# A change to a kernel

A Trainium2 kernel in raw Bass. Each change is traced through the code before it is run; then its result is given, and at the end why.

## The inputs

From the reference program:

~~~python
D_MODEL = 1024
BATCH = 1
SEQ = 128
DEPTH = 2
DEC_BATCH = 1
DEC_SEQ = 256
PAST_LEN = 128
GRID_W = 64
EPS = 1e-6
NEG_INF = -1e30
N_HEADS = 8
N_KV_HEADS = 2
GQA_GROUP = N_HEADS // N_KV_HEADS
HEAD_DIM = 64
ATTN_WIDTH = N_HEADS * HEAD_DIM
KV_WIDTH = N_KV_HEADS * HEAD_DIM
WINDOW = 128
BLOCK = 128
ROPE_THETA = 10000.0
SSD_HEADS = 8
SSD_HEADDIM = 64
SSD_WIDTH = SSD_HEADS * SSD_HEADDIM
SSD_GROUPS = 2
D_STATE = 64
BC_WIDTH = SSD_GROUPS * D_STATE
D_CONV = 5
CHUNK = 128
XBC_WIDTH = SSD_WIDTH + 2 * BC_WIDTH
MIX_WIDTH = ATTN_WIDTH + SSD_WIDTH
IN_WIDTH = ATTN_WIDTH + 2 * KV_WIDTH + XBC_WIDTH + SSD_WIDTH + 2 * SSD_HEADS
N_EXPERTS = 16
N_EXPERT_GROUPS = 4
EXPERTS_PER_GROUP = N_EXPERTS // N_EXPERT_GROUPS
TOP_K = 2
D_FF = 256
kernel_name = 'hybrid_diffusion_ssd_swa_moe_step'
~~~

The reference program's inputs, by name, type and shape:

~~~text
x_prompt: float32 [1, 128, 1024]
x_sample: float32 [1, 256, 1024]
cache_k: float32 [1, 2, 128, 2, 64]
cache_v: float32 [1, 2, 128, 2, 64]
state_ssm: float32 [1, 2, 2, 8, 64, 64]
c: float32 [1, 1024]
c_ctx: float32 [1024]
norm1_w: float32 [2, 1024]
norm2_w: float32 [2, 1024]
final_norm_w: float32 [1024]
w_ada: float32 [2, 1024, 6144]
b_ada: float32 [2, 6144]
w_in: float32 [2, 1024, 2064]
conv_w: float32 [2, 5, 768]
conv_b: float32 [2, 768]
attn_sink: float32 [2, 8]
dt_bias: float32 [2, 2, 8]
a_log: float32 [2, 2, 8]
d_skip: float32 [2, 8]
ssd_norm_w: float32 [2, 512]
w_out: float32 [2, 1024, 1024]
w_router: float32 [1024, 16]
router_bias: float32 [16]
w_gate: float32 [2, 16, 1024, 256]
w_up: float32 [2, 16, 1024, 256]
w_down: float32 [2, 16, 256, 1024]
~~~

## The kernel

This version passes the check below. Parts that the changes do not touch are left out, as marked.

~~~python
import concourse.bass as bass
from concourse import mybir
from contextlib import ExitStack
import numpy as np
P = 128
DM = 1024
KT = DM // P
DEPTH = 2
NT = 3
H = 8
HD = 64
KVH = 2
# ... lines 13 to 23 left out
CAP = 128
MORE = -(-NT * P // CAP) - 1
SMALL = 18
# ... lines 27 to 50 left out
NEG = -1e30
SCALE = HD ** -0.5
def hybrid_step(nc, x_prompt, x_sample, cache_k, cache_v, state_ssm, c, c_ctx, norm1_w, norm2_w,
# ... lines 54 to 61 left out
    with ctx:
        def sb(name, *shape):
            return ctx.enter_context(nc.sbuf_tensor(name, [P, *shape], fp32))
        def sem(name):
            return ctx.enter_context(nc.semaphore(name))
# ... lines 67 to 69 left out
        mixed = xn
        acc = xn
        hT = sb("hT", KT, NT * P)
        probs = hT[:, :, :]
# ... lines 74 to 82 left out
        scT = conv[:, :, :].rearrange("p m w -> p (m w)")[:, 0:3 * 512].rearrange("p (n c) -> p n c", n=3)
        xs_tok = sb("xs_tok", NT, 512)
        b_tok = sb("b_tok", NT, P)
        ssd = hT[:, :, :].rearrange("p k c -> p (k c)")
        gm = ssd[:, 0:12 * P].rearrange("p (d t g c) -> p d t g c", d=2, t=NT, g=2)
# ... lines 88 to 91 left out
        work = sb("work", 4, 512)
# ... lines 93 to 100 left out
        ident = sb("ident", P)
# ... lines 102 to 108 left out
        rounds = ctx.enter_context(nc.sbuf_tensor("rounds", [P, DEPTH], i32))
# ... lines 110 to 124 left out
        vec = sb("vec", DEPTH, 16 + 16 + 8 + 8)
# ... lines 126 to 146 left out
        cs = sb("cs", 2, NT, H)
# ... lines 148 to 158 left out
        bank = [ctx.enter_context(nc.psum_tensor(f"bank{i}", [P, 512], fp32)) for i in range(8)]
        landed = [sem(f"landed{i}") for i in range(SLOTS)]
        s_rows, s_x, s_small, s_state = sem("rows_landed"), sem("x_landed"), sem("small_landed"), sem("state_landed")
# ... lines 162 to 165 left out
        s_prmT, s_prm, s_cT, s_a = sem("prm_transposed"), sem("prm_copied"), sem("c_silu"), sem("a_made")
# ... lines 167 to 176 left out
        s_sc, s_scc, s_nm, s_exp, s_es, s_ptr, s_pTc, s_pv, s_attn = (sem(n) for n in (
# ... lines 178 to 182 left out
        s_xdt, s_xw, s_st, s_stc, s_snx = (sem(n) for n in (
            "xdt_made", "xw_made", "state_mm", "state_copied", "state_next"))
        s_sto, s_stoc, s_yoff, s_cdec, s_seg, s_dexp, s_scm, s_y = (sem(n) for n in (
            "state_out_transposed", "state_out_copied", "yoff_mm", "decay_rows", "seg_made", "decay_exp",
            "decay_scores", "y_mm"))
        s_yv, s_yt, s_yp, s_gss, s_grs, s_ssd = (sem(n) for n in (
            "y_skip_made", "yoff_scaled", "y_summed", "gated_sumsq", "gated_rstd", "ssd_done"))
        s_dg, s_gb, s_gbc = sem("diag_made"), sem("gate_mm"), sem("gate_copied")
        s_mt, s_mA, s_mD, s_o, s_oc, s_x1 = (sem(n) for n in (
# ... lines 192 to 194 left out
        s_iota, s_sel, s_pos, s_posm, s_oh, s_idm, s_idx, s_yidx = (sem(n) for n in (
# ... lines 196 to 205 left out
        s_rounds, o_pass, o_step, o_rows, o_add, o_c, o_pos, o_sel, o_c0 = (sem(n) for n in (
# ... lines 207 to 214 left out
        def bc(v, w):
            return v.unsqueeze(2).broadcast_to([v.shape[0], v.shape[1], w])
        def rep(v, n):
            return v.unsqueeze(1).broadcast_to([v.shape[0], n, v.shape[1]])
        def heads(v, n=H):
            return v.rearrange("p (h c) -> p h c", h=n)
        def tile_at(t):
            return (0, 132, 260)[t]
        def grp(t):
            return min(t, 1)
        STATES = ((0, 0), (1, 0), (0, 1), (1, 2))
        YOFF_BANK = (3, 4)
# ... lines 227 to 232 stand in the diff
        onesP = one[:, 0:1].broadcast_to([P, P])
        F0, F1, F2, F3, F4 = 100, 450, 550, 650, 1000
        rows = lambda w: w.rearrange("l (k p) -> (l k) p", p=P)
        done_rounds = {}
        def overflow(eng, l, step, start=None, stop=None, end=None):
            eng.wait_ge(s_rounds, l + 1)
            more = eng.value_load(rounds[0:1, l:l + 1], min_val=0, max_val=MORE)
# ... lines 240 to 253 left out
        def _(sp):
# ... lines 255 to 266 left out
            def load(s, parts):
                for dst, src in parts:
# ... lines 269 to 291 left out
            for l in range(DEPTH):
# ... lines 293 to 323 left out
                def all_used(steps):
                    sp.wait_ge(o_dn, steps + 1)
                    sp.sem_inc(o_pass, 1)
# ... lines 327 to 334 left out
        def _(pool):
            n = [0]
            def step(ins):
                n[0] += 1
                ins.then_inc(s_pool, 1)
                pool.wait_ge(s_pool, n[0])
# ... lines 341 to 362 left out
            def norm_rstd(k):
                for t in range(NT):
                    pool.wait_ge(s_ss, NT * k + t + 1)
                    v = ss[:, k, t:t + 1]
                    step(pool.tensor_scalar(v, v, 1.0 / DM, EPS, ALU.mult, ALU.add))
                    pool.tensor_tensor(rstd[:, k, t:t + 1], v, epst[:, 0:1], ALU.pow).then_inc(s_rstd, 1)
            for l in range(DEPTH):
# ... lines 370 to 382 left out
                if l == 0:
                    pool.wait_ge(s_small, 16 * SMALL)
                for t in (1, 2):
                    pool.wait_ge(s_qc, NT * l + t + 1)
                    pool.wait_ge(s_kvc, NT * l + t + 1)
                    v = qkv[:, t, 0:640].rearrange("p (h d) -> p h d", d=HD)
                    o = rot[:, t - 1, :].rearrange("p (h d) -> p h d", d=HD)
                    x1, x2 = v[:, :, 0:FREQ], v[:, :, FREQ:HD]
                    co, si = (rep(rope[:, i, t - 1, :], 10) for i in range(2))
                    x2s, x2c = (work[:, 2 * (t - 1) + i, 0:320].rearrange("p (h d) -> p h d", d=FREQ)
                                for i in range(2))
                    pool.tensor_tensor(o[:, :, 0:FREQ], x1, co, ALU.mult)
                    pool.tensor_tensor(o[:, :, FREQ:HD], x1, si, ALU.mult)
                    pool.tensor_tensor(x2s, x2, si, ALU.mult)
                    step(pool.tensor_tensor(x2c, x2, co, ALU.mult))
                    pool.tensor_tensor(o[:, :, 0:FREQ], o[:, :, 0:FREQ], x2s, ALU.subtract)
                    pool.tensor_tensor(o[:, :, FREQ:HD], o[:, :, FREQ:HD], x2c, ALU.add).then_inc(s_rope, 1)
                pool.wait_ge(s_da, l + 1)
                for t in range(NT):
                    pool.wait_ge(s_xtc, 4 * l + t + 1)
                    for d in range(2):
                        last = pool.tensor_tensor(heads(xdt[:, d, t, :]), heads(xs_tok[:, t, :]),
                                                  bc(dt[:, d, t, :], HD), ALU.mult)
                last.then_inc(s_xdt, 1)
                pool.wait_ge(s_xdt, l + 1)
                pool.wait_ge(s_ecs, l + 1)
                for k, (d, t) in enumerate(STATES):
# ... lines 410 to 415 stand in the diff
                norm_rstd(2 * l + 1)
                pool.wait_ge(s_h, 16 * NT * (l + 1))
                for e in range(E):
                    pool.wait_ge(s_idx, 2 * l + (1 if e < 4 else 2))
# ... lines 420 to 426 left out
                def gather_again(e, q):
                    pool.wait_ge(o_idx, q + 1)
                    pool.sem_inc(o_pass, 1)
# ... lines 430 to 434 left out
                pool.wait_ge(s_yidx, l + 1)
# ... lines 436 to 442 left out
                def gather_results(k):
                    pool.wait_ge(o_yst, 16 * E * k + 16 * E)
                    pool.wait_ge(o_rows, k + 1)
                    for j in range(2 * NT):
                        pool.wait_ge(o_add, 2 * NT * k + j + 1)
                        pool.sem_inc(o_pass, 1)
# ... lines 449 to 452 left out
        def _(act):
            dma = act.dma_start
            act.sem_inc(s_yc, 2)
            for b in range(2):
                act.sem_inc(y_stored[b], 16)
# ... lines 458 to 464 left out
            act.activation(prm[:, 0:120], bank[0][:, 0:120], ACT.Copy).then_inc(s_prm, 1)
# ... lines 466 to 473 left out
            for l in range(DEPTH):
                small += [(wdt[:, l, :, :], w_in[l, :, DT0:IN_W].rearrange("(k p) n -> p k n", p=P)),
                          (vec[:, l, 0:16], dt_bias[l].rearrange("d h -> (d h)").partition_broadcast(P)),
                          (vec[:, l, 16:32], a_log[l].rearrange("d h -> (d h)").partition_broadcast(P)),
                          (vec[:, l, 32:40], d_skip[l].partition_broadcast(P)),
                          (vec[:, l, 40:48], attn_sink[l].partition_broadcast(P)),
                          (ckv[:, 0, l, :], cache_k[0, l].rearrange("s k d -> s (k d)")),
                          (ckv[:, 1, l, :], cache_v[0, l].rearrange("s k d -> s (k d)"))]
# ... lines 482 to 489 stand in the diff
                act.activation(ada_row(i)[0:n, :], bank[ADA_BANK][0:n, :], ACT.Copy).then_inc(s_row, 1)
            def sumsq(k):
                l = (k - 1) // 2
# ... lines 493 to 502 left out
            def modulated(k):
                l, w = k // 2, k % 2
                act.wait_ge(s_amod, k + 1)
                for kt in range(0, KT, 2):
                    act.wait_ge(s_tr, KT * k + kt + 1)
                    for g, (a, b) in enumerate(((0, P), (P, 3 * P))):
                        last = act.activation(hT[:, kt, a:b], bank[kt][:, a:b], ACT.Identity,
                                              bias=modT[:, l, 24 * w + kt, g:g + 1],
                                              scale=amod[:, k, kt, g:g + 1])
                    last.then_inc(s_hA, 1)
            def gate_copies(l, w):
                for k in range(4):
# ... lines 515 to 524 stand in the diff
                                   bank[t][:, :].rearrange("p (a j d) -> p a j d", a=2, d=HD),
                                   ACT.Copy).then_inc(s_qc, 1)
                act.wait_ge(s_zero, l + 1)
                for m in range(XM):
                    act.wait_ge(s_xbc, XM * l + m + 1)
                    b = bank[(6 + m) % 8]
                    act.activation(xpd[:, m, 2:2 + P], b[:, 0:P], ACT.Copy)
                    act.activation(xpd[:, m, 134:390], b[:, P:3 * P], ACT.Copy).then_inc(s_xbcc, 1)
                for t in range(NT):
                    act.wait_ge(s_z, NT * l + t + 1)
                    act.activation(mixed[:, t, 512:1024], bank[4 + t][:, :], ACT.Silu).then_inc(s_zc, 1)
# ... lines 536 to 541 left out
                for i in range(4):
                    act.wait_ge(s_qtr, 4 * l + i + 1)
                    dst = qT[:, i, :, :] if i < 3 else kT[:, :, :]
                    act.activation(dst.rearrange("p a b -> p (a b)"), bank[i][:, :],
                                   ACT.Copy).then_inc(s_qTc, 1)
                act.wait_ge(s_dt1, 2 * l + 1)
                act.activation(dtu[:, :, :, :], dtu[:, :, :, :], ACT.Exp, scale=-1.0).then_inc(s_dt2, 1)
                act.wait_ge(s_dt1, 2 * l + 2)
                act.activation(dtw[:, :, :, :], dtv[:, :, :, :], ACT.Ln).then_inc(s_dt2, 1)
                for t in range(NT):
                    nk = P if t == 0 else 3 * P
                    act.wait_ge(s_nm, NT * l + t + 1)
                    for h in range(H):
                        act.activation(probs[:, h, 0:nk], probs[:, h, 0:nk], ACT.Exp, scale=SCALE,
                                       bias=nm[:, t, h:h + 1], accum_out=rs[:, t, h:h + 1]).then_inc(s_exp, 1)
                    act.activation(es[:, t, :], es[:, t, :], ACT.Exp).then_inc(s_es, 1)
                act.wait_ge(s_attn, NT * (l + 1))
                dma(snw, ssd_norm_w[l].partition_broadcast(P)).then_inc(s_snw, 16)
                for i in range(4):
                    act.wait_ge(s_xtr, 5 * l + i + 1)
                    dst = xs_tok[:, i, :] if i < NT else b_tok[:, :, :].rearrange("p t c -> p (t c)")
                    act.activation(dst, bank[i][:, 0:512 if i < NT else NT * P], ACT.Copy).then_inc(s_xtc, 1)
                act.wait_ge(s_xtr, 5 * l + 5)
                act.activation(init_st[:, :, :].rearrange("p d c -> p (d c)"), bank[4][:, :],
                               ACT.Copy).then_inc(s_stc, 1)
                act.wait_ge(s_cs, l + 1)
                act.activation(ecs[:, :, :, :], cs[:, :, :, :], ACT.Exp)
                act.activation(etot[:, :, :, :], tot[:, :, :, :], ACT.Exp)
                act.activation(wend[:, :, :, :], wend[:, :, :, :], ACT.Exp).then_inc(s_ecs, 1)
                act.wait_ge(s_sto, l + 1)
                act.activation(st_out, bank[2][:, :], ACT.Copy).then_inc(s_stoc, 1)
                act.wait_ge(s_stoc, l + 1)
                for d in range(2):
                    for jj in range(2):
                        dma(new_state[0, l, d].rearrange("(g j hh) p n -> j (hh p) g n", g=2, j=2)[jj],
                            st_out.rearrange("p (d j g n) -> p d j g n", d=2, j=2, g=2)[:, d, jj]
                            ).then_inc(s_out, 16)
                for k in range(12):
                    act.wait_ge(s_seg, 12 * l + k + 1)
# ... lines 581 to 589 stand in the diff
                act.wait_ge(s_r, l + 1)
                act.activation(rt[:, 0, :, :].rearrange("p t e -> p (t e)"), bank[0][:, 0:NT * E], ACT.Exp,
                               scale=-1.0).then_inc(s_re, 1)
                for t in range(NT):
                    for hf in range(2):
                        act.wait_ge(s_bt, 6 * l + 2 * t + hf + 1)
                        act.activation(xn[:, t, hf * 512:(hf + 1) * 512], bank[1 + 2 * t + hf][:, :],
                                       ACT.Copy).then_inc(s_btc, 1)
# ... lines 598 to 602 left out
                def store(e, b, turn):
                    act.wait_ge(s_dn, e + (E * l + 1))
                    act.wait_ge(y_stored[b], 16 * turn + (16 * (E // 2) * l + 16))
                    for hf in range(2):
                        act.activation(y_rows[:, b, hf * 512:(hf + 1) * 512], bank[5 + hf][:, :],
                                       ACT.Copy).then_inc(s_yc, 1)
                    act.wait_ge(s_yc, 2 * e + (2 * E * l + 4))
                    dma(y_exp[bass.ds(e * CAP, CAP), :], y_rows[:, b, :]).then_inc(y_stored[b], 16)
# ... lines 611 to 621 left out
                act.wait_ge(s_yidx, l + 1)
                for t in range(NT):
                    act.wait_ge(combined[t], 32 * (l + 1))
                    act.activation(acc[:, t, :], acc[:, t, :], ACT.Copy, scale=wt[:, 1, t:t + 1]).then_inc(s_w1, 1)
                if l + 1 < DEPTH:
                    ada_rows(2 * l + 2)
                def results_read(k):
# ... lines 629 to 631 left out
                    act.sem_inc(o_pass, 1)
                def again(e, q):
# ... lines 634 to 636 left out
                    for hf in range(2):
                        act.activation(y_rows[:, 0, hf * 512:(hf + 1) * 512], bank[5 + hf][:, :],
                                       ACT.Copy).then_inc(o_yc, 1)
                    act.wait_ge(o_yc, 2 * q + 2)
                    dma(y_exp[bass.ds(e * CAP, CAP), :], y_rows[:, 0, :]).then_inc(o_yst, 16)
# ... lines 642 to 645 left out
        def _(dve):
            n = [0]
            def step(ins):
                n[0] += 1
                ins.then_inc(s_dve, 1)
                dve.wait_ge(s_dve, n[0])
            dve.sem_inc(o_add, 1)
            dve.wait_ge(s_iota, 1)
            iota = work[:, 3, :].bitcast(i32)
            dve.tensor_copy(slots_f[:, :], iota[:, 0:CAP])
            dve.tensor_copy(tok_id[:, :, 0], iota[:, CAP:CAP + 3])
            dve.tensor_copy(tok_id[:, :, 1], iota[:, CAP + 3:CAP + 6])
            dve.tensor_copy(e_row[:, :], iota[:, CAP + 6:CAP + 6 + E])
            dve.tensor_copy(tie[:, :], iota[:, 160:160 + E]).then_inc(s_iota, 1)
# ... lines 660 to 667 stand in the diff
                dve.wait_ge(s_rowT, i + 1)
                mod = modT[:, :, :, :].rearrange("p l b g -> p (l b) g")
                for blk in range(ADA_BLK):
                    ins = dve.tensor_tensor(
                        mod[:, a:b, :].rearrange("p (u k) g -> p u k g", k=ADA_BLK)[:, :, blk, :],
                        bank[ADA_BANK][:, 2 * n * blk:2 * n * (blk + 1)].rearrange("p (u g) -> p u g", g=2),
                        bc(bada[:, a:b].rearrange("p (u k) -> p u k", k=ADA_BLK)[:, :, blk], 2), ALU.add)
                ins.then_inc(s_mod, 1)
                dve.wait_ge(s_mod, i + 1)
                if i == 0:
                    dve.wait_ge(s_prm, 1)
                for k in range(2 * DEPTH):
                    l, w = k // 2, k % 2
                    if a < 48 * l + 24 * w + 16 <= b:
                        dve.scalar_tensor_tensor(
                            out=amod[:, k, :, :], in0=modT[:, l, 24 * w + 8:24 * w + 16, :], scalar=1.0,
                            in1=bc(prm[:, 16 * w + 8 * l:16 * w + 8 * l + 8], 2), op0=ALU.add, op1=ALU.mult
                        ).then_inc(s_amod, 1)
# ... lines 686 to 690 left out
            def modulated(k):
                l, w = k // 2, k % 2
                dve.wait_ge(s_amod, k + 1)
                for kt in range(1, KT, 2):
                    dve.wait_ge(s_tr, KT * k + kt + 1)
                    for g, (a, b) in enumerate(((0, P), (P, 3 * P))):
                        last = dve.tensor_scalar(hT[:, kt, a:b], bank[kt][:, a:b], amod[:, k, kt, g:g + 1],
                                                 modT[:, l, 24 * w + kt, g:g + 1], ALU.mult, ALU.add)
                    last.then_inc(s_hD, 1)
            def gate_diag(l, w, k):
                i = 8 * l + 4 * w + k
                if i:
                    dve.wait_ge(s_gb, i - 1 if k >= 2 else i)
                if w == 0 and k == 0:
                    dve.wait_ge(s_out, 16 * STORES * (l + 1))
# ... lines 706 to 715 stand in the diff
                    dve.tensor_tensor(dtr[:, :, t, :], bank[3 + t][:, 256:272].rearrange("p (d h) -> p d h", d=2),
                                      vec[:, l, 0:16].rearrange("p (d h) -> p d h", d=2), ALU.add
                                      ).then_inc(s_kvc, 1)
                dve.wait_ge(s_kvc, NT * (l + 1))
# ... lines 720 to 722 left out
                for m in range(XM):
                    dve.wait_ge(s_xbcc, XM * l + m + 1)
                    tap = lambda k: prm[:, 48 + 30 * l + 6 * k + m:49 + 30 * l + 6 * k + m]
                    bias = prm[:, 108 + 6 * l + m:109 + 6 * l + m]
                    step(dve.tensor_scalar(conv[:, m, :], xpd[:, m, 0:CONVW], tap(0), bias, ALU.mult, ALU.add))
                    for k in range(1, TAPS):
                        ins = dve.scalar_tensor_tensor(out=conv[:, m, :], in0=xpd[:, m, k:k + CONVW], scalar=tap(k),
                                                       in1=conv[:, m, :], op0=ALU.mult, op1=ALU.add)
# ... lines 731 to 734 left out
                dve.tensor_scalar(dtv[:, :, :, :], dtu[:, :, :, :], 1.0, None, ALU.add).then_inc(s_dt1, 1)
                dve.wait_ge(s_dt1, 2 * l + 2)
                step(dve.tensor_scalar(dt[:, :, :, :], dtv[:, :, :, :], 1.0, None, ALU.subtract))
                step(dve.tensor_tensor(dtu[:, :, :, :], dtu[:, :, :, :], dt[:, :, :, :], ALU.subtract))
# ... lines 739 to 741 left out
                step(dve.tensor_tensor(dtu[:, :, :, :], dtu[:, :, :, :], dtw[:, :, :, :], ALU.add))
                step(dve.scalar_tensor_tensor(out=flat(dt), in0=flat(dtr), scalar=0.0, in1=flat(dtu),
                                              op0=ALU.max, op1=ALU.add))
                for d in range(2):
                    ins = dve.tensor_tensor(da[:, d, :, :], dt[:, d, :, :],
                                            rep(vec[:, l, 16 + 8 * d:24 + 8 * d], NT), ALU.mult)
                ins.then_inc(s_da, 1)
                def masked(t, h):
# ... lines 750 to 752 left out
                    dve.tensor_tensor_reduce(out=probs[:, h, 0:nk], in0=bank[(8 * t + h) % 3][:, 0:nk],
                                             in1=amask[:, m0:m0 + nk // P, :].rearrange("p a b -> p (a b)"),
                                             scale=1.0, scalar=2 * NEG, op0=ALU.add, op1=ALU.max,
                                             accum_out=mx[:, t, h:h + 1]).then_inc(s_scc, 1)
                def maxima(t):
                    dve.wait_ge(s_scc, 24 * l + 8 * (t + 1))
                    step(dve.scalar_tensor_tensor(out=mx[:, t, :], in0=mx[:, t, :], scalar=SCALE,
                                                  in1=vec[:, l, 40:48], op0=ALU.mult, op1=ALU.max))
                    dve.tensor_tensor(es[:, t, :], vec[:, l, 40:48], mx[:, t, :], ALU.subtract)
                    dve.tensor_scalar(nm[:, t, :], mx[:, t, :], -1.0, None, ALU.mult).then_inc(s_nm, 1)
                for h in range(H):
                    masked(0, h)
                maxima(0)
                for t in range(NT):
                    nk = P if t == 0 else 3 * P
                    for h in range(H):
                        k = 24 * l + 8 * t + h
                        dve.wait_ge(s_ptr, k + 1)
                        if k >= 2:
                            dve.wait_ge(s_pv, k - 1)
                        dve.tensor_copy(pT[:, h % 2, 0:nk], bank[3 + h % 2][:, 0:nk]).then_inc(s_pTc, 1)
# ... lines 774 to 778 left out
                    step(dve.tensor_tensor(den[:, t, :], rs[:, t, :], es[:, t, :], ALU.add))
                    step(dve.reciprocal(den[:, t, :], den[:, t, :]))
                    dve.wait_ge(s_pv, 24 * l + 8 * (t + 1))
                    dve.tensor_tensor(heads(mixed[:, t, 0:512]), heads(bank[PV_BANK[t]][:, :]),
                                      bc(den[:, t, :], HD), ALU.mult).then_inc(s_attn, 1)
                dve.wait_ge(s_g, l + 1)
                dve.tensor_copy(flat(cs), bank[5][:, 0:48])
                step(dve.tensor_copy(flat(tot), bank[5][:, 48:96]))
                dve.tensor_tensor(wend[:, :, :, :], tot[:, :, :, :], cs[:, :, :, :], ALU.subtract).then_inc(s_cs, 1)
                for d in range(2):
                    for g in range(2):
                        ins = dve.tensor_tensor(gm[:, d, :, g, :], heads(g_psum(g), NT),
                                                rep(tri[:, d, :], NT), ALU.mult)
# ... lines 792 to 796 left out
                for d, t in STATES[2:]:
                    for g in range(2):
                        r = slice(g * HD, (g + 1) * HD)
                        ins = dve.tensor_tensor(heads(next_st[r, d, :], 4), heads(init_st[r, d, :], 4),
                                                bc(etot[r, d, t, 4 * g:4 * g + 4], HD), ALU.mult)
                step(ins)
                dve.wait_ge(s_st, 2 * l + 2)
                nx = next_st[:, :, :].rearrange("p d c -> p (d c)")
                dve.tensor_tensor(nx, nx, bank[1][:, :], ALU.add).then_inc(s_snx, 1)
                def seg(k):
                    t, g, d = k // 4, k // 2 % 2, k % 2
                    dve.wait_ge(s_cdec, 12 * l + k + 1)
# ... lines 809 to 828 stand in the diff
                        dve.wait_ge(s_yoff, 4 * l + 2 * t)
                        for g in range(2):
                            for d in range(2):
                                ins = dve.tensor_tensor(heads(work[:, 2 + g, d * 256:(d + 1) * 256], 4),
                                                        heads(bank[YOFF_BANK[g]][:, d * 256:(d + 1) * 256], 4),
                                                        bc(ecs[:, d, t, 4 * g:4 * g + 4], HD), ALU.mult)
                        step(ins)
                        for d in range(2):
                            step(dve.tensor_tensor(heads(v, 2), heads(v, 2), work[:, 2:4, d * 256:(d + 1) * 256],
                                                   ALU.add))
                    z = mixed[:, t, 512:1024]
                    step(dve.tensor_tensor(z, v, z, ALU.mult))
                    for g in range(2):
                        zg = z[:, g * 256:(g + 1) * 256]
                        ins = dve.tensor_tensor_reduce(out=work[:, 2, g * 256:(g + 1) * 256], in0=zg, in1=zg, scale=1.0,
                                                       scalar=0.0, op0=ALU.mult, op1=ALU.add,
# ... lines 845 to 847 left out
                    for g in range(2):
                        zg = z[:, g * 256:(g + 1) * 256]
                        ins = dve.scalar_tensor_tensor(out=zg, in0=zg, scalar=grs[:, t, g:g + 1],
                                                       in1=snw[:, g * 256:(g + 1) * 256],
                                                       op0=ALU.mult, op1=ALU.mult)
                    ins.then_inc(s_ssd, 1)
                dve.wait_ge(s_snw, 16 * (l + 1))
                seg(0)
                for k in range(12):
                    if k + 1 < 12:
                        seg(k + 1)
                    decayed(k)
                    if k == 11:
                        modulation(2 * l + 1)
                        for q in range(4):
# ... lines 863 to 871 stand in the diff
                    dve.wait_ge(s_o, 6 * l + k + 1)
                    dve.tensor_tensor(work[:, k % 4, :], bank[k][:, :],
                                      gate_at[0][grp(t)][:, hf * 512:(hf + 1) * 512], ALU.mult).then_inc(s_oc, 1)
                    dve.wait_ge(s_oc, 6 * l + k + 1)
                    xx = x[:, t, hf * 512:(hf + 1) * 512]
                    dve.tensor_tensor(xx, xx, work[:, k % 4, :], ALU.add).then_inc(s_x1, 1)
# ... lines 878 to 881 left out
                R = lambda i: rt[:, i, :, :].rearrange("p t e -> p (t e)")
# ... lines 883 to 885 left out
                step(dve.tensor_scalar(R(0), R(0), 1.0, None, ALU.add))
                step(dve.reciprocal(R(0), R(0)))
                step(dve.tensor_tensor(E3(R(1)), E3(R(0)), rep(rb[:, :], NT), ALU.add))
                s4, p4, q4 = G4(R(1)), G4(R(2)), G4(R(3))
                dve.tensor_tensor(p4[:, :, 0:3], s4[:, :, 0:3], s4[:, :, 1:4], ALU.add)
                dve.tensor_tensor(q4[:, :, 0:2], s4[:, :, 0:2], s4[:, :, 2:4], ALU.add)
                step(dve.tensor_tensor(p4[:, :, 3:4], s4[:, :, 0:1], s4[:, :, 3:4], ALU.add))
# ... lines 893 to 904 left out
                first_of_max(gs, gmax, rep(tie[:, 0:4], NT), 4)
# ... lines 906 to 909 left out
                step(dve.tensor_scalar(off, ing, -NEG, NEG, ALU.mult, ALU.add))
                step(dve.tensor_tensor(R(2), R(1), R(5), ALU.mult))
                step(dve.tensor_tensor(R(2), R(2), R(6), ALU.add))
                step(dve.tensor_copy(R(3), R(2)))
                first_of_max(rt[:, 3, :, :], rt[:, 4, :, 5:6], rep(tie[:, :], NT), E)
                step(dve.tensor_scalar(R(5), R(3), 4 * NEG, None, ALU.mult))
                step(dve.tensor_tensor(R(2), R(2), R(5), ALU.add))
                first_of_max(rt[:, 2, :, :], rt[:, 4, :, 6:7], rep(tie[:, :], NT), E)
                dve.tensor_tensor(R(5), R(3), R(2), ALU.add).then_inc(s_sel, 1)
                step(dve.tensor_tensor(R(6), R(3), R(0), ALU.mult))
                dve.wait_ge(s_sel, l + 1)
                dve.tensor_reduce(gw[:, 0, :].unsqueeze(2), rt[:, 6, :, :], AX.X, ALU.add)
                step(dve.tensor_tensor(R(7), R(2), R(0), ALU.mult))
                step(dve.tensor_reduce(gw[:, 1, :].unsqueeze(2), rt[:, 7, :, :], AX.X, ALU.add))
                step(dve.tensor_tensor(R(6)[:, 0:NT], gw[:, 0, :], gw[:, 1, :], ALU.add))
                step(dve.reciprocal(R(6)[:, 0:NT], R(6)[:, 0:NT]))
                step(dve.tensor_tensor(gw[:, :, :], gw[:, :, :], rep(R(6)[:, 0:NT], 2), ALU.mult))
                dve.wait_ge(s_pos, l + 1)
                step(dve.tensor_tensor(R(1), bank[7][:, 0:NT * E], R(5), ALU.mult))
                step(dve.tensor_scalar(R(1), R(1), 1.0, None, ALU.subtract))
                for e in range(E):
                    if e >= 4:
                        dve.wait_ge(s_idm, E * l + e - 3)
                    dve.tensor_tensor(onehot[:, e % 4, :, :], rep(slots_f[:, :], NT), bc(rt[:, 1, :, e], CAP),
                                      ALU.is_equal).then_inc(s_oh, 1)
                    if e in (5, E - 1):
# ... lines 936 to 938 left out
                        step(dve.tensor_copy(R(4)[:, 16 + a:16 + b], v[:, a:b, 0]))
                        dve.tensor_tensor(idx[:, a:b], R(4)[:, 16 + a:16 + b], v[:, a:b, 1],
                                          ALU.add).then_inc(s_idx, 1)
                def result_rows(step):
                    dve.tensor_scalar(R(0), R(1), float(CAP), None, ALU.is_lt)
                    step(dve.tensor_scalar(R(6), R(1), 0.0, None, ALU.is_ge))
                    step(dve.tensor_tensor(R(0), R(0), R(6), ALU.mult))
                    step(dve.tensor_tensor(E3(R(6)), E3(R(1)), rep(e_row[:, :], NT), ALU.add))
                    for i, chosen in enumerate((3, 2)):
                        step(dve.tensor_tensor(R(5), R(chosen), R(0), ALU.mult))
                        dve.tensor_reduce(R(4)[:, 12 + 4 * i:12 + 4 * i + NT].unsqueeze(2), rt[:, 5, :, :],
                                          AX.X, ALU.add)
                        step(dve.tensor_tensor(R(7), R(5), R(6), ALU.mult))
                        step(dve.tensor_reduce(R(4)[:, 4 * i:4 * i + NT].unsqueeze(2), rt[:, 7, :, :],
# ... lines 953 to 967 stand in the diff
                        dve.tensor_copy(xgT[:, b, hf * 512:(hf + 1) * 512], bank[3 + hf][:, :]).then_inc(s_xgc, 1)
                def hidden(e, b):
                    dve.wait_ge(s_sil, e + (E * l + 1))
# ... lines 971 to 981 left out
                    copy_hidden(2 * i + 1, 1)
                    copy_rows(2 * i + 3, 1)
                    hidden(2 * i + 2, 0)
# ... lines 985 to 990 stand in the diff
                    dve.sem_inc(o_pass, 1)
                def again(e, q):
                    dve.tensor_copy(R(7)[:, 0:NT].unsqueeze(2), rt[:, 1, :, bass.ds(e, 1)]).then_inc(o_sel, 1)
                    dve.wait_ge(o_sel, q + 1)
                    dve.tensor_tensor(onehot[:, 0, :, :], rep(slots_f[:, :], NT), bc(R(7)[:, 0:NT], CAP),
                                      ALU.is_equal).then_inc(o_oh, 1)
                    dve.wait_ge(o_idm, q + 1)
                    dve.tensor_copy(R(4)[:, 16:17], bank[7][:, 64:65]).then_inc(o_c0, 1)
                    dve.wait_ge(o_c0, q + 1)
                    dve.tensor_tensor(idx[:, 0:1], R(4)[:, 16:17], bank[7][:, 65:66], ALU.add).then_inc(o_idx, 1)
# ... lines 1001 to 1007 left out
                for t in range(NT):
# ... lines 1009 to 1011 left out
                    step(dve.scalar_tensor_tensor(out=a, in0=xg[t], scalar=wt[:, 0, t:t + 1], in1=a,
                                                  op0=ALU.mult, op1=ALU.add))
                def add_results(k):
# ... lines 1015 to 1019 left out
                    result_rows(round_step)
                    assert n[0] == RESULT_STEPS
                    dve.sem_inc(o_rows, 1)
                    for j in range(2 * NT):
                        t, i = j // 2, j % 2
                        dve.wait_ge(o_c, 16 * 2 * NT * k + 16 * (j + 1))
                        dve.scalar_tensor_tensor(out=acc[:, t, :], in0=xg[0], scalar=wt[:, i, t:t + 1],
                                                 in1=acc[:, t, :], op0=ALU.mult, op1=ALU.add).then_inc(o_add, 1)
                        dve.wait_ge(o_add, 2 * NT * k + j + 2)
                    dve.sem_inc(o_pass, 1)
                overflow(dve, l, again, start=next_round, stop=add_results)
                dve.wait_ge(s_gbc, 8 * l + 8)
                for t in range(NT):
# ... lines 1033 to 1035 left out
                    dve.tensor_tensor(x[:, t, :], x[:, t, :], a, ALU.add).then_inc(s_x2, 1)
# ... lines 1037 to 1044 left out
        def _(pe):
            mm, tr = pe.matmul, pe.transpose
            pe.sem_inc(o_dn, 1)
# ... lines 1048 to 1051 left out
            tr(bank[0][:, 0:120], prm_rows[0:120, :], ident[0:120, 0:120]).then_inc(s_prmT, 1)
            tr(bank[1][:, 0:96], bada_rows[0:96, :], ident[0:96, 0:96]).then_inc(s_prmT, 1)
# ... lines 1054 to 1097 left out
            for l in range(DEPTH):
# ... lines 1099 to 1107 left out
                if l == 0:
                    pe.wait_ge(s_small, 16 * SMALL)
# ... lines 1110 to 1117 left out
                for m in range(XM):
# ... lines 1119 to 1125 left out
                    for kt in range(KT):
                        last = mm(bank[(6 + m) % 8][:, 0:3 * P], slot(v)[:, kt, col:col + P], hT[:, kt, :],
# ... lines 1128 to 1142 left out
                for t in range(NT):
# ... lines 1144 to 1150 left out
                    for j in range(4):
                        last = tr(bank[t][:, j * P:(j + 1) * P], src[:, j * P:(j + 1) * P], ident[:, :])
# ... lines 1153 to 1155 left out
                for i, src in enumerate((ckv[:, 0, l, :], rot[:, 0, 512:640], rot[:, 1, 512:640], qkv[:, 0, 512:640])):
                    last = tr(bank[3][:, i * P:(i + 1) * P], src, ident[:, :])
                last.then_inc(s_qtr, 1)
                def scores(t, h):
# ... lines 1160 to 1162 left out
                    r = slice(HD * (h // 4), HD * (h // 4 + 1))
# ... lines 1164 to 1166 left out
                       start=True, stop=True).then_inc(s_sc, 1)
                pe.wait_ge(s_qTc, 4 * (l + 1))
                pe.wait_ge(s_zc, NT * (l + 1))
                pe.wait_ge(s_xbcc, XM * (l + 1))
# ... lines 1171 to 1189 stand in the diff
                            pe.wait_ge(s_attn, NT * l + 1)
                        kv = HD * (h // 4)
                        vals = (qkv[:, 0, 640:768],) if t == 0 else (ckv[:, 1, l, :], qkv[:, 1, 640:768],
                                                                     qkv[:, 2, 640:768])
                        for a in range(parts):
                            last = mm(bank[PV_BANK[t]][:, h * HD:(h + 1) * HD], pT[:, h % 2, a * P:(a + 1) * P],
                                      vals[a][:, kv:kv + HD], start=a == 0, stop=a == parts - 1)
                        last.then_inc(s_pv, 1)
                pe.wait_ge(s_silu, XM * (l + 1))
                for t in range(NT):
                    o = tile_at(t)
                    for m in range(4):
                        last = tr(bank[t][:, m * P:(m + 1) * P], conv[:, m, o:o + P], ident[:, :])
                    last.then_inc(s_xtr, 1)
                for t in range(NT):
                    o = tile_at(t)
                    last = tr(bank[3][:, t * P:(t + 1) * P], conv[:, 4, o:o + P], ident[:, :])
                last.then_inc(s_xtr, 1)
                pe.wait_ge(s_state, 64 * (l + 1))
                for d in range(2):
                    for jj in range(2):
                        i = 2 * d + jj
                        last = tr(bank[4][:, i * P:(i + 1) * P],
                                  st_in[:, d, jj, :, :].rearrange("p g n -> p (g n)"), ident[:, :])
# ... lines 1214 to 1221 left out
                for i in range(6):
                    t, g = i // 2, i % 2
                    o, r = tile_at(t), slice(g * HD, (g + 1) * HD)
# ... lines 1225 to 1229 left out
                for k, (d, t) in enumerate(STATES):
                    pe.wait_ge(s_xw, 4 * l + k + 1)
                    for g in range(2):
                        r = slice(g * HD, (g + 1) * HD)
                        last = mm(bank[k // 2][r, d * 256:(d + 1) * 256], b_tok[:, t, g * HD:(g + 1) * HD],
# ... lines 1235 to 1244 left out
                def from_states(t):
                    o = tile_at(t)
                    for d, s in ((0, init_st), (1, next_st)) if t == 1 else ((1, init_st), (0, next_st)):
                        for g in range(2):
                            r = slice(g * HD, (g + 1) * HD)
# ... lines 1250 to 1255 left out
                def decay_rows(k):
                    t, g, d = k // 4, k // 2 % 2, k % 2
                    if k >= 2:
                        pe.wait_ge(s_seg, 12 * l + k - 1)
# ... lines 1260 to 1263 left out
                    last.then_inc(s_cdec, 1)
# ... lines 1265 to 1267 left out
                pe.wait_ge(s_xdt, l + 1)
                decay_rows(0)
                decay_rows(1)
                for p in range(6):
# ... lines 1272 to 1279 left out
                    pe.wait_ge(s_scm, 12 * l + 2 * p + 2)
                    for h in range(4):
                        hh = 4 * g + h
                        for d in range(2):
                            last = mm(bank[Y_BANK[t]][:, hh * HD:(hh + 1) * HD],
                                      scT[:, (2 * p + d) % 3, h * P:(h + 1) * P],
                                      xdt[:, d, t, hh * HD:(hh + 1) * HD], start=d == 0, stop=d == 1)
                    last.then_inc(s_y, 1)
                fill(l, 1000)
                ada_columns(2 * l + 1)
                pe.wait_ge(s_seg, 12 * (l + 1))
# ... lines 1291 to 1303 stand in the diff
                        for kt in range(KT):
                            last = mm(bank[3 * hf + t][:, :], tok(kt, t), slot(u + hf)[:, kt, :],
                                      start=kt == 0, stop=kt == KT - 1)
                        last.then_inc(s_o, 1)
# ... lines 1308 to 1320 left out
                for t in range(NT):
                    for hf in range(2):
                        for j in range(4):
                            last = tr(bank[1 + 2 * t + hf][:, j * P:(j + 1) * P], tok(4 * hf + j, t), ident[:, :])
# ... lines 1325 to 1342 left out
                def rows_transposed(buf, done):
                    for kt in range(KT):
                        last = tr(bank[3 + kt // 4][:, kt % 4 * P:(kt % 4 + 1) * P], buf[:, kt * P:(kt + 1) * P],
                                  ident[:, :])
# ... lines 1347 to 1412 left out
                def banks_read(steps):
                    pe.wait_ge(o_yc, 2 * steps)
                    pe.sem_inc(o_pass, 1)
# ... lines 1416 to 1448 left out
~~~

## The check

Each version is built for the chip and then run in the instruction-level simulator with its race detector on. The run must end, and the outputs must be finite and agree with the reference within bounds. A version can fail by a data race, a semaphore race, a deadlock, NaN or inf, wrong values, a read of memory that it has not written, or a refusal by the build. The simulator fills memory that was never written with NaN and refuses most reads of bytes that still belong to an earlier tile.

## Change 1, to the kernel above

~~~diff
--- before.py
+++ after.py
@@ -227,6 +227,8 @@
         Y_BANK = (6, 5, 0)
         PV_BANK = (5, 6, 5)
         ADA_BANK = 7
+        MIX_BANK = (5, 6, 7, 1, 2, 0, 3, 4)
+        MIX_ACT = (0, 1, 2, 3, 5)
         GATE_BANK = ((6, 7, 1, 2), (6, 7, 0, 1))
         g_psum = lambda g: bank[5][:, 96:96 + NT * P] if g else bank[6][:, 0:NT * P]
         STORES = 2 + 4
@@ -410,6 +412,9 @@
                     pool.tensor_tensor(heads(work[:, k, :]), heads(xdt[:, d, t, :]),
                                        bc(wend[:, d, t, :], HD), ALU.mult).then_inc(s_xw, 1)
                 for t in range(NT):
+                    pool.tensor_tensor(heads(xs_tok[:, t, :]), heads(xs_tok[:, t, :]), bc(vec[:, l, 32:40], HD),
+                                       ALU.mult).then_inc(s_yv, 1)
+                for t in range(NT):
                     pool.wait_ge(s_gss, NT * l + t + 1)
                     step(pool.tensor_scalar(gss[:, t, :], gss[:, t, :], 1.0 / 256, EPS, ALU.mult, ALU.add))
                     pool.tensor_tensor(grs[:, t, :], gss[:, t, :], epst[:, 0:2], ALU.pow).then_inc(s_grs, 1)
@@ -482,8 +487,6 @@
             assert len(small) == SMALL
             for dst, src in small:
                 dma(dst, src).then_inc(s_small, 16)
-            act.wait_ge(s_small, 16 * SMALL)
-            act.activation(vec[:, :, 16:32], vec[:, :, 16:32], ACT.Exp).then_inc(s_a, 1)
             def ada_rows(i):
                 n = 2 * (ADA_CUT[i] - (0, *ADA_CUT)[i])
                 act.wait_ge(s_ada, ADA_CUT[i])
@@ -515,10 +518,14 @@
                     act.wait_ge(s_gb, 8 * l + 4 * w + k + 1)
                     act.activation(gate_at[w][k // 2][:, (k % 2) * 512:(k % 2 + 1) * 512],
                                    bank[GATE_BANK[w][k]][:, :], ACT.Copy).then_inc(s_gbc, 1)
-            ada_rows(0)
             for l in range(DEPTH):
                 sumsq(2 * l)
+                if l == 0:
+                    ada_rows(0)
                 modulated(2 * l)
+                if l == 0:
+                    act.wait_ge(s_small, 16 * SMALL)
+                    act.activation(vec[:, :, 16:32], vec[:, :, 16:32], ACT.Exp).then_inc(s_a, 1)
                 for t in range(NT):
                     act.wait_ge(s_q, NT * l + t + 1)
                     act.activation(qkv[:, t, 0:AW].rearrange("p (j a d) -> p a j d", a=2, d=HD),
@@ -581,9 +588,9 @@
                     act.activation(work[:, k % 2, :], work[:, k % 2, :], ACT.Exp).then_inc(s_dexp, 1)
                 ada_rows(2 * l + 1)
                 gate_copies(l, 0)
-                for kt in range(0, KT, 2):
+                for kt in MIX_ACT:
                     act.wait_ge(s_mt, KT * l + kt + 1)
-                    act.activation(hT[:, kt, :], bank[kt][:, 0:3 * P], ACT.Copy).then_inc(s_mA, 1)
+                    act.activation(hT[:, kt, :], bank[MIX_BANK[kt]][:, 0:3 * P], ACT.Copy).then_inc(s_mA, 1)
                 gate_copies(l, 1)
                 sumsq(2 * l + 1)
                 modulated(2 * l + 1)
@@ -660,8 +667,6 @@
             dve.wait_ge(s_prmT, 2)
             dve.tensor_copy(bada[:, :], bank[1][:, 0:96]).then_inc(s_bada, 1)
             dve.wait_ge(s_bada, 1)
-            dve.wait_ge(s_a, 1)
-            step(dve.tensor_scalar(vec[:, :, 16:32], vec[:, :, 16:32], -1.0, None, ALU.mult))
             def modulation(i):
                 a, b = (ADA_BLK * v for v in ((0, *ADA_CUT)[i], ADA_CUT[i]))
                 n = (b - a) // ADA_BLK
@@ -706,10 +711,14 @@
                 col = 16 + 24 * w + 4 * (k % 2)
                 dve.tensor_tensor(diags(w, k), rep(ident[:, :], 4),
                                   bc(modT[:, l, col:col + 4, k // 2], P), ALU.mult).then_inc(s_dg, 1)
-            modulation(0)
             for l in range(DEPTH):
                 normed(2 * l)
+                if l == 0:
+                    modulation(0)
                 modulated(2 * l)
+                if l == 0:
+                    dve.wait_ge(s_a, 1)
+                    step(dve.tensor_scalar(vec[:, :, 16:32], vec[:, :, 16:32], -1.0, None, ALU.mult))
                 for t in range(NT):
                     dve.wait_ge(s_kv, NT * l + t + 1)
                     dve.tensor_copy(qkv[:, t, 512:768], bank[3 + t][:, 0:256])
@@ -809,20 +818,19 @@
                     if k >= 2:
                         dve.wait_ge(s_scm, 12 * l + k - 1)
                     w = heads(work[:, k % 2, :], 4)
-                    step(dve.tensor_tensor(w, heads(bank[1 + k % 2][:, :], 4),
-                                           bc(cs[:, d, t, 4 * g:4 * g + 4], P), ALU.subtract))
-                    dve.tensor_scalar(work[:, k % 2, :], work[:, k % 2, :], 0.0, None, ALU.min).then_inc(s_seg, 1)
+                    dve.tensor_tensor(w, heads(bank[1 + k % 2][:, :], 4),
+                                      bc(cs[:, d, t, 4 * g:4 * g + 4], P), ALU.subtract).then_inc(s_seg, 1)
                 def decayed(k):
                     t, g, d = k // 4, k // 2 % 2, k % 2
                     dve.wait_ge(s_dexp, 12 * l + k + 1)
                     if k >= 3:
                         dve.wait_ge(s_y, 6 * l + (k - 3) // 2 + 1)
-                    dve.tensor_tensor(heads(scT[:, k % 3, :], 4), heads(work[:, k % 2, :], 4),
-                                      rep(gm[:, d, t, g, :], 4), ALU.mult).then_inc(s_scm, 1)
+                    dve.scalar_tensor_tensor(out=heads(scT[:, k % 3, :], 4), in0=heads(work[:, k % 2, :], 4),
+                                             scalar=1.0, in1=rep(gm[:, d, t, g, :], 4), op0=ALU.min,
+                                             op1=ALU.mult).then_inc(s_scm, 1)
                 def finish(t):
                     v = xs_tok[:, t, :]
-                    dve.wait_ge(s_xdt, l + 1)
-                    step(dve.tensor_tensor(heads(v), heads(v), bc(vec[:, l, 32:40], HD), ALU.mult))
+                    dve.wait_ge(s_yv, NT * l + t + 1)
                     dve.wait_ge(s_y, 6 * l + 2 * t + 2)
                     step(dve.tensor_tensor(v, v, bank[Y_BANK[t]][:, :], ALU.add))
                     if t:
@@ -863,9 +871,9 @@
                             gate_diag(l, 0, q)
                     if k % 4 == 3:
                         finish(k // 4)
-                for kt in range(1, KT, 2):
+                for kt in sorted(set(range(KT)) - set(MIX_ACT)):
                     dve.wait_ge(s_mt, KT * l + kt + 1)
-                    dve.tensor_copy(hT[:, kt, :], bank[kt][:, 0:3 * P]).then_inc(s_mD, 1)
+                    dve.tensor_copy(hT[:, kt, :], bank[MIX_BANK[kt]][:, 0:3 * P]).then_inc(s_mD, 1)
                 dve.wait_ge(s_gbc, 8 * l + 4)
                 for k in range(6):
                     hf, t = k // 3, k % 3
@@ -953,15 +961,8 @@
                                                AX.X, ALU.add))
                         dve.tensor_tensor(wt[:, i, :], gw[:, i, :], R(4)[:, 12 + 4 * i:12 + 4 * i + NT], ALU.mult)
                         step(dve.tensor_copy(y_idx[:, i, :], R(4)[:, 4 * i:4 * i + NT]))
-                result_rows(step)
-                dve.sem_inc(s_yidx, 1)
                 top = R(4)[:, 8:9]
                 step(dve.tensor_reduce(top, bank[7][:, 48:64], AX.X, ALU.max))
-                step(dve.tensor_scalar(R(4)[:, 9:10], top, float(CAP), None, ALU.is_gt))
-                for k in range(2, MORE + 1):
-                    step(dve.tensor_scalar(R(4)[:, 10:11], top, float(k * CAP), None, ALU.is_gt))
-                    step(dve.tensor_tensor(R(4)[:, 9:10], R(4)[:, 9:10], R(4)[:, 10:11], ALU.add))
-                dve.tensor_copy(rounds[:, l:l + 1], R(4)[:, 9:10]).then_inc(s_rounds, 1)
                 def copy_rows(e, b):
                     dve.wait_ge(s_tx, e + (E * l + 1))
                     for hf in range(2):
@@ -985,6 +986,13 @@
                 copy_hidden(E - 2, 0)
                 hidden(E - 1, 1)
                 copy_hidden(E - 1, 1)
+                result_rows(step)
+                dve.sem_inc(s_yidx, 1)
+                step(dve.tensor_scalar(R(4)[:, 9:10], top, float(CAP), None, ALU.is_gt))
+                for k in range(2, MORE + 1):
+                    step(dve.tensor_scalar(R(4)[:, 10:11], top, float(k * CAP), None, ALU.is_gt))
+                    step(dve.tensor_tensor(R(4)[:, 9:10], R(4)[:, 9:10], R(4)[:, 10:11], ALU.add))
+                dve.tensor_copy(rounds[:, l:l + 1], R(4)[:, 9:10]).then_inc(s_rounds, 1)
                 def next_round(k):
                     dve.tensor_scalar(R(1), R(1), float(CAP), None, ALU.subtract).then_inc(o_pos, 1)
                     dve.wait_ge(o_pos, k + 1)
@@ -1171,19 +1179,24 @@
                 fill(l, 100)
                 for h in range(H):
                     scores(0, h)
+                def turned(t, h):
+                    k = 24 * l + 8 * t + h
+                    pe.wait_ge(s_exp, k + 1)
+                    if 8 * t + h >= 2:
+                        pe.wait_ge(s_pTc, k - 1)
+                    for a in range(1 if t == 0 else 3):
+                        last = tr(bank[3 + h % 2][:, a * P:(a + 1) * P], probs[:, h, a * P:(a + 1) * P],
+                                  ident[:, :])
+                    last.then_inc(s_ptr, 1)
+                turned(0, 0)
                 for t in range(NT):
                     parts = 1 if t == 0 else 3
                     for h in range(H):
                         k = 24 * l + 8 * t + h
-                        pe.wait_ge(s_exp, k + 1)
-                        if 8 * t + h >= 2:
-                            pe.wait_ge(s_pTc, k - 1)
-                        for a in range(parts):
-                            last = tr(bank[3 + h % 2][:, a * P:(a + 1) * P], probs[:, h, a * P:(a + 1) * P],
-                                      ident[:, :])
-                        last.then_inc(s_ptr, 1)
                         if t + 1 < NT:
                             scores(t + 1, h)
+                        if 8 * t + h + 1 < NT * H:
+                            turned(t + (h + 1) // H, (h + 1) % H)
                         fill(l, F0 + (F1 - F0) * (8 * t + h + 1) // 24)
                         pe.wait_ge(s_pTc, k + 1)
                         if t == 2 and h == 0:
@@ -1291,13 +1304,15 @@
                 pe.wait_ge(s_mod, 2 * l + 2)
                 gate_rows(l, 0, range(4))
                 pe.wait_ge(s_gbc, 8 * l + 4)
-                pe.wait_ge(s_ssd, NT * (l + 1))
                 for kt in range(KT):
+                    if kt == KT // 2:
+                        pe.wait_ge(s_ssd, NT * (l + 1))
                     for t in range(NT):
-                        last = tr(bank[kt][:, t * P:(t + 1) * P], mixed[:, t, kt * P:(kt + 1) * P], ident[:, :])
+                        last = tr(bank[MIX_BANK[kt]][:, t * P:(t + 1) * P], mixed[:, t, kt * P:(kt + 1) * P],
+                                  ident[:, :])
                     last.then_inc(s_mt, 1)
-                pe.wait_ge(s_mA, 4 * (l + 1))
-                pe.wait_ge(s_mD, 4 * (l + 1))
+                pe.wait_ge(s_mA, len(MIX_ACT) * (l + 1))
+                pe.wait_ge(s_mD, (KT - len(MIX_ACT)) * (l + 1))
                 for hf in range(2):
                     arrived(u + hf)
                     for t in range(NT):
~~~

### Trace

1. Hunks in order.
- a. New constants `MIX_BANK = (5,6,7,1,2,0,3,4)` and `MIX_ACT = (0,1,2,3,5)`.
- b. Pool scales `xs_tok[:, t]` in place by `vec[:, l, 32:40]` and increments `s_yv`.
- c, d. ACT: the Exp of `vec[:, :, 16:32]` (`s_small`, `s_a`) moves after `modulated(0)`; `ada_rows(0)` moves after `sumsq(0)`.
- e. ACT copies `hT[:, kt]` for kt in `MIX_ACT` from `bank[MIX_BANK[kt]]` (`s_mt`, `s_mA`).
- f, g. DVE: the `s_a` wait and the negation move after `modulated(0)`; `modulation(0)` moves after `normed(0)`.
- h. `seg` loses `min(.,0)`; `decayed` applies `min(.,1)` then the multiply; `finish` waits `s_yv` in place of `s_xdt` and the scaling.
- i. DVE copies kt 4, 6, 7 (`s_mD`).
- j, k. `result_rows`, `s_yidx` and the `rounds` chain move after the expert loop; `top` stays.
- l. PE: the probability transposes become `turned`, issued one head ahead (banks 3/4, `s_exp`, `s_pTc`, `s_ptr`).
- m. PE: the `s_ssd` wait moves to kt 4; banks are remapped; `s_mA`/`s_mD` targets become 5 and 3.

2. Hunk h, values. `decay_rows(k)` fills `bank[1 + k % 2]` (its matmul lines are left out), and `seg` forms `w = bank - bc(cs[:, d, t, ...], P)` over the full 128×128 block for four heads. `cs` is copied from `bank[5][:, 0:48]` and by its use in `ecs`, `wend = tot - cs` is a cumulative sum of `da = dt * vec[16:32]`, with `vec[16:32] = -exp(a_log)` and `dt` a softplus. So `cs` is monotone along the chunk. One triangle of `w` is ≤ 0 and the other is ≥ 0, growing to the sum of `dt·exp(a_log)` over up to 127 positions. The removed `tensor_scalar(..., 0.0, None, ALU.min)` clamped exactly that positive triangle.

3. Does anything clamp before the exponential now? ACT waits `s_seg >= 12l+k+1` and runs `activation(work[:, k % 2, :], work[:, k % 2, :], ACT.Exp)` directly on the difference. fp32 exp overflows above about 88.7. Over 127 positions that needs a mean `dt·|A|` of 0.70. With softplus near 0.7 and `|A|` at 1 the sum already sits at the limit; with a small `dt` near 0.05 it needs `|A|` near 14 plus the spread from the projection. The distributions of `a_log` and `dt_bias` are left out. There are 2 layers × 2 directions × 8 heads × 3 tiles = 96 sums, and one above 88.7 puts +inf into `work`. The Trainium skill, ScalarE: Activation LUTs, states that exp overflows for far positive input and that out-of-range inputs are clamped in the profile stage, so the chip and a plain fp32 model may differ; in fp32 arithmetic the result is inf.

4. Does the inf reach an output? `decayed` computes `min(work, 1.0) * gm`. min(inf, 1) = 1, and `gm` carries `tri`, so the product is 0. In the kept triangle exp(w) ≤ 1 and the min changes nothing, so `scT` equals the earlier value. The outputs stay finite; the inf exists only on the way, written by ACT into `work[:, k % 2]` and read by DVE as `in0`. That is a non-finite intermediate that the earlier version never held.

5. Hunk h, ordering. `seg(k)` for k ≥ 2 waits `s_scm >= 12l+k-1`, the completion of `decayed(k-2)`, the last reader of `work[:, k % 2]`. `s_seg` now rides on the subtract, which is also the reader of `bank[1 + k % 2]`; PE's `decay_rows(k)` waits `s_seg >= 12l+k-1`, for k=2 `seg(0)`, for k=11 `seg(9)`. Counts stay 12 per layer. One PSUM input in `seg`, none in `decayed`, all fp32.

6. Hunk b. Writers of `xs_tok[:, t]`: ACT copies, waited by `s_xtc >= 4l+t+1`. Earlier readers: the Pool `xdt` multiplies, complete at `pool.wait_ge(s_xdt, l + 1)` ahead of the new block. `vec[32:40]` landed under `pool.wait_ge(s_small, 16 * SMALL)`. Operands are SBUF only, legal on GpSimd. `finish(t)` waits `s_yv >= 3l+t+1`: 1, 2, 3, then 4, 5, 6, matching three increments per layer, provided no left-out line also increments `s_yv`. The block precedes the `s_gss` waits, so `finish` cannot block it.

7. Hunks c, d, f, g. ACT order: `sumsq(0)`, `ada_rows(0)`, `modulated(0)` waiting `s_amod >= 1`. DVE: `normed(0)`, `modulation(0)` (gives `s_amod`), `modulated(0)`, then `s_a`. `s_a` needs ACT's `modulated(0)`, which needs `s_amod` and `s_tr`, both produced before the DVE wait. `s_tr` transposes write banks 0 to 7, bank 7 being `ADA_BANK` and bank 1 holding data already copied under `s_bada`; the PE waits between `s_mod` and those transposes are left out (lines 1054 to 1107). The negation still precedes the `da` multiply on DVE and closes with `step`.

8. Hunk l. `turned(0,0)` waits `s_exp >= 24l+1`, writes bank 3. Trip (0,0): `scores(1,0)`, `turned(0,1)` into bank 4, then PV after `s_pTc >= k+1`. Trip (0,1): `turned(0,2)` into bank 3 waits `s_pTc >= k-1 = 24l+1`, the copy of head 0. Trip (0,7): `scores(1,7)`, then `turned(1,0)` waits `s_exp >= 24l+9`, needing `s_nm` of tile 1, hence `masked(1,7)`; that needs `scores(1,7)` and the copy of (0,7), whose `s_ptr` came in trip (0,6) and whose `s_pv >= k-1` wait (PV of head 5) is met. No cycle, if `maxima(1)` stands before DVE's `s_pv >= 8(t+1)` wait; lines 774 to 778 are left out. If it stood after, PV(0,7) would sit behind `turned(1,0)` and hang. `masked(t+1,h)` overwrites `probs[:, h]`; `turned(t,h)` is issued before `scores(t+1,h)` as before. Trip (2,7): 24 < 24 is false, giving 24 increments.

9. Hunks e, i, m. kt 0 to 3 read `mixed[:, t, 0:512]`, attention output, and write banks 5, 6, 7, 1 before `s_ssd`. `finish(2)` reads bank 0 (`Y_BANK[2]`) and banks 3, 4 (`YOFF_BANK`); those belong to kt 5, 6, 7, after the wait. Banks 6, 7, 1 held gates, copied by `s_gbc >= 8l+4`. Bank 5 is `Y_BANK[1]`, read in `finish(1)` at k=7; PE waits `s_seg >= 12(l+1)`, and `seg(11)` comes later on DVE, after the `step` on that add. `hT` aliases `gm`, last read by `decayed(11)`; PE waited `s_scm >= 12l+12` at p=5 before any `s_mt`. Counts: 5 ACT, 3 DVE, on distinct banks, and PE waits both before reusing banks 0 to 5.

10. Hunks j, k. `top` is `R(4)[:, 8:9]`; `result_rows` writes `R(4)` columns 0–2, 4–6, 12–14, 16–18, leaving 8. It reads `R(1)`, `R(2)`, `R(3)`, `gw`, none written by the printed expert loop. Waiters of `s_yidx` (Pool, ACT) and `s_rounds` come after their expert loops, and DVE's loop needs neither. The first `idx` add reads `R(4)[:, 16+a:16+b]` without a `step`, and many waited instructions now lie before the write to columns 16–18.

11. Weighing. The synchronisation closes on the printed lines, with the attention lookahead (step 8) and bank 7 at start (step 7) resting partly on left-out waits. The one fault that follows from printed lines is the unclamped Exp of steps 2 to 4: it is independent of schedule, depends on input size, and produces inf on the way though the later min removes it. The forecast is a non-finite intermediate in `work`, with a pass as the close alternative if the sums stay under 88.7 or only outputs are tested.

Verdict before the run: it produces NaN or inf (chance of passing: 42 in 100).

### Result

The version produced NaN or inf.

~~~text
NonfiniteError: dt.float32@work_set+512:[[2048, 128], [1, 512]]_acted has 2572 nonfinite elements, 3.924560546875%
~~~

## Trying a fix

Steps 2 to 4 found it. Offset 512 with row 2048 and 512 columns is `work[:, 1, :]`, an odd `k`; 2572 of its 65536 elements are non-finite. The clamp must precede `ACT.Exp`, so `seg` needs it back; the later `min` in `decayed` comes too late.

~~~diff
--- before.py
+++ after.py
@@ -819,6 +819,7 @@
                         dve.wait_ge(s_scm, 12 * l + k - 1)
                     w = heads(work[:, k % 2, :], 4)
-                    dve.tensor_tensor(w, heads(bank[1 + k % 2][:, :], 4),
-                                      bc(cs[:, d, t, 4 * g:4 * g + 4], P), ALU.subtract).then_inc(s_seg, 1)
+                    step(dve.tensor_tensor(w, heads(bank[1 + k % 2][:, :], 4),
+                                           bc(cs[:, d, t, 4 * g:4 * g + 4], P), ALU.subtract))
+                    dve.tensor_scalar(work[:, k % 2, :], work[:, k % 2, :], 0.0, None, ALU.min).then_inc(s_seg, 1)
                 def decayed(k):
                     t, g, d = k // 4, k // 2 % 2, k % 2
~~~

With every argument of the Exp at most 0, `work` stays within 0 to 1, and the `min` with 1.0 in `decayed` alters nothing. `s_seg` still rises once per `seg`, now after the clamp, and `step` orders the clamp behind the subtract. The remaining risk is a second fault that this one hid, in the remapped banks or the moved `result_rows`; their printed waits close, so a pass is likely. Chance of passing: 82 in 100.

The patched version passed the check.

The pass confirms that the restored `ALU.min` ahead of the Exp cures the fault, and that no fault hidden behind it stops the check, though the version was not run on a chip. The range 0 to 1 holds for what the Exp writes, not for all of `work`, which also holds the differences before it. By step 4 `scT` is the same with and without the clamp, so the patch removes the inf on the way and not a wrong output. It gives up the single instruction in `seg`, and the `min` with 1.0 in `decayed` is now redundant. A per-head `dve.tensor_scalar`, subtracting a `cs` column and then taking the minimum with 0.0, is another form, untested, with `s_seg` raised once, on the last head. No other hunk was tested alone.

## Why change 1 failed

The deciding rule comes from the result: a non-finite result of an ACT `activation` stops the run, even where a later `min` would remove it. Before the change the clamp to 0.0 kept the Exp at or below 1. The Trainium skill, ScalarE: Activation LUTs, says both that exp overflows far positive and that out-of-range inputs are clamped.

The trace in hindsight. Steps 2 to 4 decided it, and the verdict followed them. Step 2 inferred the monotone `cs` partly from left-out matmul lines, and step 3 left the sizes of `dt` and `a_log` open; the result settles that some Exp results overflow and that intermediates are tested. Step 4's finite outputs were not run with the clamp missing. Steps 7 and 8 rested partly on left-out waits, and step 9 covered only `gm` among the aliases of `hT`. The patched version keeps `turned`, `MIX_BANK`, the `s_yv` increments and the moved start-up, so those doubts close for the simulator only.

To carry over. When a clamp is moved from before an Exp to after it, bound the Exp's argument over the whole tile, masked triangle included, against about 88.7. An inf in the intermediate fails this check even where a later min removes it.
